# A change to a kernel

A Trainium2 kernel in raw Bass for eight cores. Each change is traced through the code before it is run; then its result is given, and at the end why.

## The inputs

From the reference program:

~~~python
D_MODEL = 1024
BATCH = 1
SEQ = 512
DEPTH = 1
HEAD_DIM = 64
ROPE_THETA = 10000.0
EPS = 1e-6
SWA_Q_HEADS = 8
SWA_KV_HEADS = 2
SWA_WINDOW = 128
SWA_BLOCK = 128
MOBA_HEADS = 8
MOBA_BLOCK = 256
MOBA_TOPK = 3
MOBA_Q_CHUNK = 16
GLA_HEADS = 4
GLA_DK = 64
GLA_DV = 128
GLA_GATE_RANK = 16
GLA_TAU = 16.0
GLA_CHUNK = 64
N_BRANCH = 3
SWA_WIDTH = SWA_Q_HEADS * HEAD_DIM
MOBA_WIDTH = MOBA_HEADS * HEAD_DIM
GLA_WIDTH = GLA_HEADS * GLA_DV
D_FF = -(-8 * D_MODEL // (3 * 256)) * 256
IN_SIZES = (
    SWA_Q_HEADS * HEAD_DIM, SWA_KV_HEADS * HEAD_DIM, SWA_KV_HEADS * HEAD_DIM,
    MOBA_HEADS * HEAD_DIM, MOBA_HEADS * HEAD_DIM, MOBA_HEADS * HEAD_DIM,
    GLA_HEADS * GLA_DK, GLA_HEADS * GLA_DK, GLA_HEADS * GLA_DV,
    GLA_GATE_RANK, GLA_HEADS * GLA_DV,
    N_BRANCH * D_MODEL,
)
D_IN = sum(IN_SIZES)
kernel_name = "hybrid_swa_moba_gla_block"
_drawn_inputs = setup_inputs
def setup_inputs(seed: int = 0) -> dict:
    key = jax.random.key(seed)
    ks = jax.random.split(key, 24)
    f32 = jnp.float32
    nrm = lambda k, shape, scale: jax.random.normal(k, shape, f32) * scale
    gain = lambda k, shape: 1.0 + 0.05 * jax.random.normal(k, shape, f32)
    return {
        "x": nrm(ks[0], (BATCH, SEQ, D_MODEL), 1.0),
        "positions": jnp.broadcast_to(jnp.arange(SEQ, dtype=jnp.int32), (BATCH, SEQ)),
        "attn_norm": gain(ks[1], (DEPTH, D_MODEL)),
        "w_in": nrm(ks[2], (DEPTH, D_MODEL, D_IN), D_MODEL ** -0.5),
        "swa_q_norm": gain(ks[3], (DEPTH, HEAD_DIM)),
        "swa_k_norm": gain(ks[4], (DEPTH, HEAD_DIM)),
        "swa_sinks": nrm(ks[5], (DEPTH, SWA_Q_HEADS), 0.5),
        "moba_q_norm": gain(ks[6], (DEPTH, HEAD_DIM)),
        "moba_k_norm": gain(ks[7], (DEPTH, HEAD_DIM)),
        "gla_w_alpha": nrm(ks[8], (DEPTH, GLA_GATE_RANK, GLA_HEADS * GLA_DK), GLA_GATE_RANK ** -0.5),
        "gla_b_alpha": nrm(ks[9], (DEPTH, GLA_HEADS * GLA_DK), 0.1),
        "gla_out_norm": gain(ks[10], (DEPTH, GLA_DV)),
        "w_branch_swa": nrm(ks[11], (DEPTH, SWA_WIDTH, D_MODEL), SWA_WIDTH ** -0.5),
        "w_branch_moba": nrm(ks[12], (DEPTH, MOBA_WIDTH, D_MODEL), MOBA_WIDTH ** -0.5),
        "w_branch_gla": nrm(ks[13], (DEPTH, GLA_WIDTH, D_MODEL), GLA_WIDTH ** -0.5),
        "w_out": nrm(ks[14], (DEPTH, D_MODEL, D_MODEL), D_MODEL ** -0.5),
        "ffn_norm": gain(ks[15], (DEPTH, D_MODEL)),
        "w_ffn_gate": nrm(ks[16], (DEPTH, D_MODEL, D_FF), D_MODEL ** -0.5),
        "w_ffn_up": nrm(ks[17], (DEPTH, D_MODEL, D_FF), D_MODEL ** -0.5),
        "w_ffn_down": nrm(ks[18], (DEPTH, D_FF, D_MODEL), D_FF ** -0.5),
    }
def setup_inputs(seed=0):
    import zlib
    import numpy as np
    out = dict(_drawn_inputs(seed))
    spreads = {}
    factors = {'swa_q_norm': 8.0,
     'swa_k_norm': 8.0,
     'swa_sinks': 200.0,
     'moba_q_norm': 8.0,
     'moba_k_norm': 8.0,
     'gla_b_alpha': 3.664,
     'gla_out_norm': 2.91}
    for name, (base, spread) in spreads.items():
        noise = np.random.default_rng([zlib.crc32(name.encode()), seed]).standard_normal(out[name].shape)
        drawn = base * np.exp(spread * noise) if base else spread * noise
        out[name] = __import__('jax').numpy.asarray(drawn.astype(out[name].dtype))
    for name, factor in factors.items():
        out[name] = (out[name] * factor).astype(out[name].dtype)
    return out
~~~

## The kernel

This version passes the check below. Parts that the changes do not touch are left out, as marked.

~~~python
from contextlib import ExitStack
import numpy as np
import concourse.bass as bass
from concourse import mybir
F32 = mybir.dt.float32
F32R = mybir.dt.float32r
BF16 = mybir.dt.bfloat16
I32 = mybir.dt.int32
ALU = mybir.AluOpType
ACT = mybir.ActivationFunctionType
AX_X = mybir.AxisListType.X
NCORES = 8
P = 128
D = 1024
S = 512
OWN = S // NCORES
T = S // P
K = D // P
HD = 64
HEADS = 8
KV = 2
PAIRS = HEADS // 2
GH, GDK, GDV = 4, 64, 128
GK = GH * GDK
RANK = 16
F = 2816
FH = F // 2
FK = F // P
WIN = 2 * P
EPS = 1e-6
NEG = -1e30
PAST = S - OWN
C_QA, C_KA, C_VA, C_QB, C_KB, C_VB = 0, 512, 640, 768, 1280, 1792
C_QG, C_KG, C_VG, C_LOW, C_R, C_GATE = 2304, 2560, 2816, 3328, 3344, 3856
KGA_W = GK + RANK
PANELS = [("kga", K, KGA_W, 4, (1, 1, 1, 1, 2, 2)), ("kb", K, 512, 4, 4), ("q", K, 1024, 0, 2), ("gate0", K, 1024, 0, 2),
# ... lines 37 to 40 left out
FW = [512, 512, FH - 1024]
# ... lines 42 to 44 left out
CHUNK = 8192
SLOTS = 13
SCRATCH = 256
MORE_SLOTS = [("rope", ("gate1", 2)), ("keys_T", ("gate1", 4)), ("linear_values", ("gate2", 4)), ("decays", ("gate2", 4)),
              ("first_rests", ("vb", 0)), ("first_rows", ("vb", 0)), ("last_rests", ("vb", K - 1)),
              ("last_rows", ("vb", K - 1)), ("probabilities", ("br2", 2))]
MORE_SLOT = {}
ALL_SLOTS = SLOTS
# ... lines 53 to 55 left out
def pieces(kt, per):
    sizes = per if isinstance(per, tuple) else [min(per, kt - k) for k in range(0, kt, per)]
    first = [sum(sizes[:n]) for n in range(len(sizes))]
    return list(zip(first, sizes))
CHUNKS = []
AT = {}
STEP = {}
DONE = {}
CHUNK_STEP = []
_n = _off = 0
for _name, _kt, _w, _blocks, _per in PANELS:
    _starts = dict(pieces(_kt, _per))
    for _k in range(_kt):
        if _k in _starts:
# ... lines 70 to 72 left out
            _off += P * _cols
        AT[_name, _k] = (len(CHUNKS) - 1, (_k - _first) * _w)
        if _k == _kt - 1 and _blocks:
            for _t in range(_blocks):
                _n += 1
# ... lines 78 to 82 left out
STREAM = _off
KV_STEPS = [(name, k, w) for name, kt, w, blocks, _ in PANELS if blocks for k in range(kt)]
KV_AT = {(name, k): n for n, (name, k, w) in enumerate(KV_STEPS)}
HI_RING = 4
PLACE = []
AT_ONCE = -1
# ... lines 89 to 91 left out
for _i in range(len(CHUNKS)):
    if not _free:
        _free.append((PLACE[_freed][0], _freed))
        _free += [(MORE_SLOT[name], _freed) for name, past in MORE_SLOTS if AT[past][0] == _freed]
        _freed += 1
    _s, _dep = _free.pop(0)
    _uses[_s] += 1
    PLACE.append((_s, _uses[_s], _dep))
HEAD = 16
X_PIECES = [(0, 1), (1, 2), (2, 3), (3, 4), (4, 6), (6, 8)]
X_PIECE = {k: n for n, (a, b) in enumerate(X_PIECES) for k in range(a, b)}
WARM_UP = 8
COLS = [slice(0, 256), slice(256, 512)]
HALVES_ORDER = [0, 1, 4, 5, 2, 3, 6, 7]
SS_Q = T * HEADS
Q_FG, Q_GQ, Q_GKB, Q_GKA, Q_SINK, Q_GLAG, NS = 0, 8, 72, 136, 200, 204, 208
def build_layer(nc, x_head, x_T, x_own, small_in, weights, out):
    ctx = ExitStack()
    with ctx:
        def sem(name):
            return ctx.enter_context(nc.semaphore(name))
        R_RING = 384
        assert nc.sbuf_base <= R_RING, nc.sbuf_base
        R_H = R_RING + SLOTS * CHUNK
        R_WHI = R_H + 2 * K * S * 4
        R_ROPE = R_WHI + HI_RING * 2048
        R_LA = R_ROPE + 8192
        R_KB = R_LA + 8192
        R_VG = R_KB + T * 512 * 4
        R_REST = R_VG + T * 512 * 4
        assert K * S * 2 == CHUNK
        def at(name, shape, dt, offset):
            return nc.alloc_sbuf_tensor_at(name, shape, dt, offset=offset)
        R_VB = R_REST
        R_KGA = R_VB + T * 512 * 4
        R_KT = R_KGA + T * GK * 4
# ... lines 128 to 151 left out
        invf = at("invf", [P, HD // 2], F32, R_LA + 4096 + 2560)
        x_all = at("x_all", [P, HEAD + K * S], F32, R_KB - HEAD * 4)
        xT = x_all[:, HEAD:].rearrange("p (k s) -> p k s", k=K)
        gcol, posi, unseen = x_all[:, 0:K], x_all[:, K:K + T + 1].bitcast(I32), x_all[:, K + T + 1:K + T + 2]
        kb = at("kb", [P, T, HEADS, HD], F32, R_KB)
        vg = at("vg", [P, T, 512], F32, R_VG)
        off = [R_REST]
        def small(name, shape, dt=F32):
            n = 1
            for v in shape[1:]:
                n *= v
            t = at(name, shape, dt, off[0])
            off[0] += -(-n * (2 if dt == BF16 else 4) // 32) * 32
            return t
        vb = small("vb", [P, T, HEADS, HD])
        sq_a = at("sq_a", [P, K // 2, S], F32, R_VB)
        sq_b = at("sq_b", [P, K // 2, S], F32, R_KT)
        la_h = at("la_h", [P, T + 2, GK], F32R, R_VB)
        la_l = at("la_l", [P, T + 2, GK], F32R, R_KT)
        act_f = at("act_f", [P, FH], F32, R_VB)
        th = at("th", [P, 512], F32, R_VB + FH * 4)
        kga = small("kga", [P, T, GK])
        osb = at("osb", [P, 2, GDV], F32, R_KGA)
        osq = at("osq", [P, 2, GDV], F32, R_KGA + 1024)
        ybT = at("ybT", [P, PAIRS, OWN], F32, R_KGA + 1024)
        tg1 = at("tg1", [P, 512], F32, R_KGA + 2048)
        vgo = at("vgo", [OWN, 2, GDV], F32, R_KGA)
        st = at("st", [P, 2, GDV], F32, R_KGA + 1024)
        kT = small("kT", [P, PAIRS, S])
        x_ab = at("x_ab", [P, 512], F32, off[0])
        kva = small("kva", [P, 2, 2 * P])
        R_KAT = off[0]
        kaT = small("kaT", [P, WIN])
        yaT = at("yaT", [P, PAIRS, OWN], F32, R_KAT)
        R_QT = off[0]
        qT = small("qT", [P, PAIRS, P])
        raw_m = at("raw_m", [P, 4, P], F32, R_QT)
        mT = at("mT", [P, K, OWN], F32, R_QT)
        qf = small("qf", [P, 512])
        hO = small("hO", [P, K, OWN])
        qex = small("qex", [P, 2 * GDK])
        qd = small("qd", [P, 2 * GDK])
        decT = small("decT", [P, 4, OWN])
        am = small("am", [P, 2, OWN])
        ctri = small("ctri", [P, OWN])
        R_LOW = off[0]
# ... lines 198 to 201 left out
        R_CTK = off[0]
# ... lines 203 to 213 left out
        mask_w = small("mask_w", [P, WIN], BF16)
        ident = small("ident", [P, P])
        identb = small("identb", [P, P], BF16)
        after_m = small("after_m", [P, P], F32R)
# ... lines 218 to 226 left out
        ry = small("ry", [P, 48])
        ru = small("ru", [P, 48])
        rr = small("rr", [P, 9])
        mx = small("mx", [P, 8])
        den = small("den", [P, 8])
        esk = small("esk", [P, PAIRS])
        tg0 = small("tg0", [P, 512])
        tg = [tg0[:, :], tg1[:, :], tg2[:, :]]
        assert off[0] <= nc.sbuf_top, off[0]
        qn = qf[:, :].rearrange("p (h d) -> p h d", d=HD)
        PS = ctx.enter_context(nc.psum_tensor("PS", [P, 8, 512], F32))
        w_landed = [sem(f"w_landed{s}") for s in range(ALL_SLOTS)]
        xT_landed = [sem(f"xT_landed{n}") for n in range(len(X_PIECES))]
        small_landed = sem("small_landed")
        r_ready, r2_ready = sem("r_ready"), sem("r2_ready")
        own_landed = sem("own_landed")
        out_landed = [sem(f"out_landed{n}") for n in range(2)]
        pe_steps = sem("pe_steps")
        hi_done, lo_done = sem("hi_done"), sem("lo_done")
        act_seq, dve_seq, pool_seq = sem("act_seq"), sem("dve_seq"), sem("pool_seq")
        consts, freqs, ones_set = sem("consts"), sem("freqs"), sem("ones_set")
        x_squared, hT_hi, hT_lo, hO_ready = (sem(n) for n in ("x_squared", "hT_hi", "hT_lo", "hO_ready"))
        sq_added, x_sums = sem("sq_added"), sem("x_sums")
        ang_ready, sin_done, tables_done = sem("ang_ready"), sem("sin_done"), sem("tables_done")
        kga_out, low_T, low_out, z_done, z_read = (sem(n) for n in ("kga_out", "low_T", "low_out", "z_done", "z_read"))
        soft_done, la_ready, la_rounded, la_split = (sem(n) for n in ("soft_done", "la_ready", "la_rounded", "la_split"))
        sums_done, decay_done, qdecay_out = (sem(n) for n in ("sums_done", "decay_done", "qdecay_out"))
        kdec_ready, qdec_ready, dec_T, dec_out = (sem(n) for n in ("kdec_ready", "qdec_ready", "dec_T", "dec_out"))
        kb_out, q_out, kva_out = sem("kb_out"), sem("q_out"), sem("kva_out")
        kb_roped, q_roped, ka_roped = sem("kb_roped"), sem("q_roped"), sem("ka_roped")
        kT_T, kT_out, qT_T, qT_out, kaT_out = (
# ... lines 258 to 275 left out
        BANK = {"q": 0, "gate0": 1, "gate1": 0, "rqg": 4, "gate2": 0, "br0": 4, "br2": 3, "br1": 7, "out": 3,
                "fg0": 4, "fu0": 5, "fg1": 6, "fu1": 7, "fg2": 0, "fu2": 1, "down0": 4, "down1": 5}
        KV_BANK = {"kga": (0, 1, 2, 3), "kb": (4, 5, 6, 7), "kva": (0, 0), "vg": (6, 7, 1, 5), "vb": (6, 7, 1, 5)}
        PM_BANK = (6, 7, 1, 5)
        PMT_BANK = (3, 0, 2, 4)
        PW_BANK = (2, 3)
        T_BANK = (2, 0)
        BANK2 = {"br1": 5, "out": 6}
        def rows_of(i, h):
            half = h if i < 2 else 1 - h
            return slice(half * OWN, (half + 1) * OWN)
        def slot_of(name, k, c0, c1):
            chunk, first = AT[name, k]
            return ring[PLACE[chunk][0]][:, first + c0:first + c1]
        def lo_of(name, k, w):
            chunk, first = AT[name, k]
            return ring_lo[PLACE[chunk][0]][:, first:first + w]
        def landed(engine, name, k):
            chunk, first = AT[name, k]
            if first == 0:
                s, use, _ = PLACE[chunk]
                engine.wait_ge(w_landed[s], 16 * use)
        @block.sync
        def _(sp_):
            def load_xT(n):
                k0, k1 = X_PIECES[n]
                if n == 0:
                    sp_.dma_start(x_all[:, 0:HEAD + S], x_head).then_inc(xT_landed[n], 16)
                else:
                    src = bass.AP(x_T.tensor, (k0 - 1) * P * S, [[(k1 - k0) * S, P], [1, (k1 - k0) * S]])
                    sp_.dma_start(xT[:, k0:k1, :].rearrange("p k s -> p (k s)"), src).then_inc(xT_landed[n], 16)
            load_xT(0)
            for i, (first, cols) in enumerate(CHUNKS):
                s, use, dep = PLACE[i]
                if dep != AT_ONCE:
                    sp_.wait_ge(pe_steps, CHUNK_STEP[dep])
                if dep == AT["vb", 0][0] and PLACE[i - 1][2] != dep:
                    sp_.dma_start(x_ab[:, :], x_own).then_inc(own_landed, 16)
                src = bass.AP(weights.tensor, first, [[cols, P], [1, cols]])
                sp_.dma_start(ring[s][:, 0:cols], src).then_inc(w_landed[s], 16)
                if i + 1 < len(X_PIECES):
                    load_xT(i + 1)
                if i == AT["kb", 0][0]:
                    sp_.dma_start(smalls[:, :], small_in).then_inc(small_landed, 16)
            for n, c in enumerate(COLS):
                sp_.wait_ge(y_final, n + 1)
                sp_.dma_start(out[:, c], x_ab[:, c]).then_inc(out_landed[n], 16)
            for n in range(2):
                sp_.wait_ge(out_landed[n], 16)
        @block.gpsimd
        def _(pool):
            G = nc.gpsimd
            seq = [0]
            def link(ins):
                seq[0] += 1
                ins.then_inc(pool_seq, 1)
                pool.wait_ge(pool_seq, seq[0])
            def keep(tile, op, base, step, mult, fill):
                n = tile.shape[1]
                return G.affine_select(out=tile, in_=tile, compare_op=op, fill=fill, base=base,
                                       pattern=[[step, n]], channel_multiplier=mult)
            link(G.memset(ident[:, :], 0.0))
            G.iota(column[:, :], pattern=[[1, S]], base=0, channel_multiplier=0, allow_small_or_imprecise_dtypes=True)
            keep(ident[:, :], ALU.not_equal, 0, -1, 1, 1.0).then_inc(consts, 1)
            after, own, past = raw_m[:, 0, :], raw_m[:, 1, :], raw_m[:, 3, :]
            G.memset(raw_m[:, 0:3, :], 1.0)
            G.memset(ctri[:, :], 1.0)
# ... lines 343 to 345 left out
            keep(after, ALU.is_gt, 0, -1, 1, 0.0)
            keep(own[:, 0:OWN], ALU.is_gt, 0, -1, 1, 0.0)
            keep(own[:, OWN:P], ALU.is_ge, OWN, 1, -1, 0.0)
            for d in (0, OWN, -OWN):
                link(keep(fold[:, :], ALU.not_equal, d, -1, 1, 1.0))
            link(G.memset(past[0:OWN, :], 1.0))
            link(G.memset(own[OWN:P, 0:OWN], 0.0))
            link(G.memset(own[0:OWN, OWN:P], 0.0))
            for h in range(2):
                link(keep(ctri[h * OWN:(h + 1) * OWN, :], ALU.is_ge, 0, 1, -1, 0.0))
            link(G.tensor_copy(identb[:, :], ident[:, :]))
            for n, m in enumerate((after_m, own_m, ones_r, past_m)):
                G.tensor_copy(m[:, :], raw_m[:, n, :])
            G.tensor_copy(cmask[:, :], ctri[:, :]).then_inc(consts, 1)
            pool.wait_ge(consts, 2)
            pool.wait_ge(xT_landed[0], 16)
            link(G.tensor_scalar(kmask[:, :], column[:, :], unseen, NEG, ALU.is_lt, ALU.mult))
            for h in range(2):
                rows = slice(h * OWN, (h + 1) * OWN)
                link(keep(kmask[rows, PAST:S], ALU.is_ge, 0, -1, 1, NEG))
            link(G.tensor_copy(mask_m[:, :], kmask[:, :]))
            for h in range(2):
                rows = slice(h * OWN, (h + 1) * OWN)
                link(keep(kmask[rows, S - WIN:S], ALU.is_gt, S - WIN - PAST + P, 1, -1, NEG))
            G.tensor_copy(mask_w[:, :], kmask[:, S - WIN:S]).then_inc(consts, 1)
        @block.scalar
        def _(act):
            A = nc.scalar.activation
            seq = [0]
            def link(ins):
                seq[0] += 1
                ins.then_inc(act_seq, 1)
                act.wait_ge(act_seq, seq[0])
            def round_hi(ns):
                for n in ns:
                    name, k, w = KV_STEPS[n]
                    landed(act, name, k)
                    if n >= HI_RING:
                        act.wait_ge(pe_steps, STEP[KV_STEPS[n - HI_RING][:2]])
                    A(whi[n % HI_RING][:, 0:w], slot_of(name, k, 0, w), ACT.Copy).then_inc(hi_done, 1)
            def steps(name):
                return range(KV_AT[name, 0], KV_AT[name, 0] + K)
            act.wait_ge(ones_set, 1)
            A(rr[:, 7:8], ones[:, 0:1], ACT.Copy)
            for k in range(K):
                act.wait_ge(xT_landed[X_PIECE[k]], 16)
                A(hT_h[:, k, :], xT[:, k, :], ACT.Copy, scale=gcol[:, k:k + 1]).then_inc(hT_hi, 1)
                round_hi(steps("kga")[k:k + 1])
            for k in range(K):
                if k % 2 == 0:
                    round_hi(steps("kb")[k // 2:k // 2 + 1])
                sq = sq_a[:, k, :] if k < K // 2 else sq_b[:, k - K // 2, :]
                A(sq, xT[:, k, :], ACT.Square).then_inc(x_squared, 1)
            act.wait_ge(ang_ready, 1)
            A(ang[:, 0:2, :, :], ang[:, 0:2, :, :], ACT.Sin).then_inc(sin_done, 1)
            round_hi(steps("kb")[K // 2:])
            act.wait_ge(r_ready, 1)
            act.wait_ge(hO_ready, 1)
            for t in range(T):
                act.wait_ge(pe_steps, DONE["kb", t])
                A(kb[:, t, :, :], PS[:, KV_BANK["kb"][t], :].rearrange("p (h d) -> p h d", d=HD), ACT.Copy,
                  scale=rr[:, t:t + 1])
                A(kb_sq[:, t, :], PS[:, KV_BANK["kb"][t], :], ACT.Square, scale=rr[:, t:t + 1]).then_inc(kb_out, 1)
            round_hi(steps("kva")[:4])
            act.wait_ge(pe_steps, DONE["q", 0])
            A(qf[:, :], PS[:, 0, :], ACT.Copy, scale=rr[:, 4:5]).then_inc(q_out, 1)
            act.wait_ge(z_read, 1)
            last = A(sp[:, :, :], PS[:, 4:8, 0:GK], ACT.Abs)
            link(last)
            link(A(sp[:, :, :], sp[:, :, :], ACT.Exp, scale=-1.0))
            A(sp[:, :, :], sp[:, :, :], ACT.Ln, bias=1.0).then_inc(soft_done, 1)
            round_hi(steps("kva")[4:])
            act.wait_ge(la_ready, 1)
            A(la_h[:, :, :], la[:, :, :], ACT.Copy).then_inc(la_rounded, 1)
            def gate(b):
                act.wait_ge(pe_steps, DONE[f"gate{b}", 0])
                A(tg[b], PS[:, BANK[f"gate{b}"], :], ACT.Tanh, scale=rr[:, 5:6]).then_inc(gate_out, 1)
            gate(0)
            act.wait_ge(pe_steps, DONE["kva", 1])
            for t in range(2):
                A(kva[:, t, :], PS[:, 0, t * 2 * P:(t + 1) * 2 * P], ACT.Copy,
                  scale=rr[:, T - 2 + t:T - 1 + t]).then_inc(kva_out, 1)
            round_hi(steps("vg")[:4])
# ... lines 429 to 438 left out
            for i in range(PAIRS):
                act.wait_ge(kT_T, i + 1)
                A(kT[:, i, :], PS[:, 2 + i % 2, :], ACT.Copy).then_inc(kT_out, 1)
            act.wait_ge(qT_T, 1)
            A(qT[:, :, :], PS[:, 0, :].rearrange("p (i n) -> p i n", i=PAIRS), ACT.Copy).then_inc(qT_out, 1)
            for t in range(T):
                act.wait_ge(pe_steps, DONE["vg", t])
                A(vg[:, t, :], PS[:, KV_BANK["vg"][t], :], ACT.Copy, scale=rr[:, t:t + 1]).then_inc(vg_out, 1)
            act.wait_ge(kdec_ready, 1)
            act.wait_ge(vg_out, T)
            A(vgo[:, :, :], vg[OWN:P, T - 1, :].rearrange("p (i e v) -> p i e v", e=2, v=GDV)[:, :, 0, :],
              ACT.Copy).then_inc(vgo_out, 1)
            round_hi(steps("vb")[:4])
            for n, i in enumerate((0, 2, 1, 3)):
                act.wait_ge(m_max, n + 1)
# ... lines 454 to 464 left out
            A(pwT[:, 0:2, :, :], PS[:, PW_BANK[0], :].rearrange("p (i t n) -> p i t n", i=2, t=2),
              ACT.Copy).then_inc(pw_out, 1)
            act.wait_ge(y_done, 1)
            A(yaT[:, :, :], PS[:, 4, 0:PAIRS * OWN].rearrange("p (i n) -> p i n", i=PAIRS),
              ACT.Copy).then_inc(y_out, 1)
            act.wait_ge(o_done, 1)
            for t, f in ((osb, ACT.Copy), (osq, ACT.Square)):
# ... lines 472 to 474 left out
            round_hi(steps("vb")[4:6])
# ... lines 476 to 479 left out
            round_hi(steps("vb")[6:])
            for i in (0, 2):
                act.wait_ge(pm_T, i + 1)
                A(pmT[:, i, :, :], PS[:, PMT_BANK[i], :].rearrange("p (t n) -> p t n", t=T), ACT.Copy).then_inc(pm_out, 1)
            for t in range(T):
                act.wait_ge(pe_steps, DONE["vb", t])
                A(vb[:, t, :, :], PS[:, KV_BANK["vb"][t], :].rearrange("p (h d) -> p h d", d=HD), ACT.Copy,
                  scale=rr[:, t:t + 1]).then_inc(vb_out, 1)
            for n in range(2):
                act.wait_ge(m_T, n + 1)
                rows = PS[:, T_BANK[n], 0:4 * OWN].rearrange("p (k h n) -> p k h n", h=2, n=OWN)
                for half in range(2):
                    k = 4 * half + 2 * n
                    A(mT[:, k:k + 2, :], rows[:, :, half, :], ACT.Copy, scale=0.5).then_inc(m_out, 1)
            act.wait_ge(x2_ready, 2)
            A(th[:, :], x_ab[:, :], ACT.Square, accum_out=ss[:, 0:1]).then_inc(x2_sq, 1)
            act.wait_ge(r2_ready, 1)
            for g in range(3):
# ... lines 498 to 502 left out
        def _(dve):
            V = nc.vector
            seq = [0]
            def link(ins):
                seq[0] += 1
                ins.then_inc(dve_seq, 1)
                dve.wait_ge(dve_seq, seq[0])
            FACTOR = 64 / 9
            def mean_square(rows, a, n, scale):
                link(V.tensor_scalar(rv[rows, a:n], ss[rows, a:n], FACTOR * scale, FACTOR * EPS, ALU.mult, ALU.add))
            def rsqrt(rows, a, n):
                v, y, u = rv[rows, a:n], ry[rows, a:n], ru[rows, a:n]
                link(V.tensor_scalar(y.bitcast(I32), v.bitcast(I32), 1, None, ALU.logical_shift_right))
                link(V.tensor_scalar(y.bitcast(I32), y.bitcast(I32), -1.0, float(0x5F3759DF), ALU.mult, ALU.add))
                link(V.tensor_tensor(u, y, y, ALU.mult))
                link(V.scalar_tensor_tensor(u, u, -0.5, v, ALU.mult, ALU.mult))
                link(V.scalar_tensor_tensor(y, u, 1.5, y, ALU.add, ALU.mult))
                link(V.tensor_tensor(u, y, y, ALU.mult))
                link(V.tensor_tensor(u, u, v, ALU.mult))
                link(V.scalar_tensor_tensor(u, u, -10 / 3, u, ALU.add, ALU.mult))
                link(V.scalar_tensor_tensor(y, u, 5.0, y, ALU.add, ALU.mult))
# ... lines 524 to 530 left out
            def split_lo(ns):
                for n in ns:
                    name, k, w = KV_STEPS[n]
                    dve.wait_ge(hi_done, n + 1)
                    V.tensor_tensor(lo_of(name, k, w), slot_of(name, k, 0, w), whi[n % HI_RING][:, 0:w].bitcast(F32),
                                    ALU.subtract).then_inc(lo_done, 1)
            def steps(name):
                return range(KV_AT[name, 0], KV_AT[name, 0] + K)
# ... lines 539 to 581 left out
            def rope(xs, a, b, ct, st_, n, heads, done, at_=0):
                full = [P, n, heads, HD]
                rs = ry[:, at_:at_ + n * heads].rearrange("p (t h) -> p t h", t=n).unsqueeze(3).to_broadcast(full)
                link(V.tensor_tensor(xs, xs, rs, ALU.mult))
                V.tensor_tensor(a, xs, ct.unsqueeze(2).to_broadcast(full), ALU.mult)
                link(V.tensor_tensor(b, xs, st_.unsqueeze(2).to_broadcast(full), ALU.mult))
                V.tensor_tensor(xs[:, :, :, 0:half], a[:, :, :, 0:half], b[:, :, :, half:HD], ALU.add)
                V.tensor_tensor(xs[:, :, :, half:HD], a[:, :, :, half:HD], b[:, :, :, 0:half],
                                ALU.add).then_inc(done, 1)
# ... lines 591 to 623 left out
            split_lo(steps("kva")[:4])
            dve.wait_ge(consts, 3)
            dve.wait_ge(z_done, 1)
            V.tensor_scalar(la[:, 0:T, :], PS[:, 4:8, 0:GK], 0.0, None, ALU.min).then_inc(z_read, 1)
# ... lines 628 to 638 left out
            split_lo(steps("kva")[4:])
            dve.wait_ge(la_rounded, 1)
            V.tensor_tensor(la_l[:, :, :], la[:, :, :], la_h[:, :, :].bitcast(F32), ALU.subtract).then_inc(la_split, 1)
            def rope_keys(n):
                t0 = 2 * n
                rope(kb[:, t0:t0 + 2, :, :], ropa[:, :, :, :], ropb[:, :, :, :], ctk[:, t0:t0 + 2, :],
                     stk[:, t0:t0 + 2, :], 2, HEADS, kb_roped, HEADS * t0)
                dve.wait_ge(kb_roped, n + 1)
# ... lines 647 to 695 left out
            V.tensor_copy(pwT[:, 2:4, :, :],
                          PS[:, PW_BANK[1], :].rearrange("p (i t n) -> p i t n", i=2, t=2)).then_inc(pw_out, 1)
            split_lo(steps("vb")[:4])
            dve.wait_ge(o_out, 1)
            link(V.reduce_sum(ss[:, 0:2], osq[:, :, :], AX_X))
# ... lines 701 to 707 left out
            V.scalar_tensor_tensor(qf[:, :], tg[0], 1.0, PS[:, BANK["br0"], :], ALU.add, ALU.mult).then_inc(br0_read, 1)
            split_lo(steps("vb")[4:])
            for i in (1, 3):
                dve.wait_ge(pm_T, i + 1)
# ... lines 712 to 715 left out
                          .rearrange("p (i n) -> p i n", i=PAIRS)).then_inc(y_out, 1)
            dve.wait_ge(gate_out, 3)
            dve.wait_ge(br0_read, 1)
            dve.wait_ge(pe_steps, DONE["br2", 0])
            link(V.scalar_tensor_tensor(mrg[:, :], tg[2], 1.0, PS[:, BANK["br2"], :], ALU.add, ALU.mult))
            link(V.tensor_tensor(mrg[:, :], mrg[:, :], qf[:, :], ALU.add))
            def half_whole(name, n):
                if n == 0:
                    dve.wait_ge(half_done[name], 1)
                    return PS[:, BANK[name], 0:256]
                dve.wait_ge(pe_steps, DONE[name, 0])
                return PS[:, BANK2[name], 0:256]
            for n, c in enumerate(COLS):
                link(V.scalar_tensor_tensor(qf[:, c], tg[1][:, c], 1.0, half_whole("br1", n), ALU.add, ALU.mult))
                V.tensor_tensor(mrg[:, c], mrg[:, c], qf[:, c], ALU.add).then_inc(merged, 1)
            dve.wait_ge(own_landed, 16)
            dve.wait_ge(m_T, 2)
            for n, c in enumerate(COLS):
                V.tensor_tensor(x_ab[:, c], x_ab[:, c], half_whole("out", n), ALU.add).then_inc(x2_ready, 1)
                dve.wait_ge(h2_T, n + 1)
                rows = PS[:, T_BANK[n], 0:4 * OWN].rearrange("p (k h n) -> p k h n", h=2, n=OWN)
                for half in range(2):
                    k = 4 * half + 2 * n
                    V.tensor_tensor(hO[:, k:k + 2, :], rows[:, :, half, :],
                                    sm[:, Q_FG + k:Q_FG + k + 2].unsqueeze(2).to_broadcast([P, 2, OWN]),
                                    ALU.mult).then_inc(h2_out, 1)
            dve.wait_ge(x2_sum, 1)
            link(V.tensor_scalar(rv[:, 0:1], PS[:, 1, 0:1], FACTOR / D, FACTOR * EPS, ALU.mult, ALU.add))
            rsqrt(every, 0, 1)
            V.tensor_scalar(rr[:, 7:8], ry[:, 0:1], 0.5, None, ALU.mult)
            V.scalar_tensor_tensor(rr[:, 8:9], ry[:, 0:1], 0.5, ry[:, 0:1], ALU.mult, ALU.mult).then_inc(r2_ready, 1)
# ... lines 747 to 762 left out
            for n, c in enumerate(COLS):
                dve.wait_ge(pe_steps, DONE[f"down{n}", 0])
                V.tensor_tensor(x_ab[:, c], x_ab[:, c], PS[:, BANK[f"down{n}"], 0:256], ALU.add).then_inc(y_final, 1)
        @block.tensor
        def _(pe):
            mm = nc.tensor.matmul
            tr = nc.tensor.transpose
            def kv_panel(name, blocks, free=None, before=None, rows_hi=None, rows_lo=None):
                w = next(p[2] for p in PANELS if p[0] == name)
                shared = len(blocks) == 2
                for k in range(K):
                    n = KV_AT[name, k]
                    if before:
                        before(k)
                    def product(j, part):
                        rows = slice(blocks[j] * P, (blocks[j] + 1) * P)
                        c0 = j * w if shared else 0
                        weights_ = lo_of(name, k, w) if part == 2 else whi[n % HI_RING][:, 0:w]
                        return mm(PS[:, KV_BANK[name][j], c0:c0 + w], (hT_l if part == 1 else hT_h)[:, k, rows], weights_,
                                  start=k == 0 and part == 0 and not (shared and j), stop=k == K - 1 and part == 2,
                                  skip_group_check=shared)
                    def wait_for(part):
                        if part == 0:
                            pe.wait_ge(hi_done, n + 1)
                            if rows_hi:
                                pe.wait_ge(rows_hi, k + 1)
                        if part == 1 and rows_lo:
                            pe.wait_ge(rows_lo, k + 1)
                        if part == 2:
                            pe.wait_ge(lo_done, n + 1)
                    if k < K - 1 and not (k == 0 and free):
                        for part in range(3):
                            wait_for(part)
                            for j in range(len(blocks)):
                                last = product(j, part)
                        last.then_inc(pe_steps, 1)
                        continue
                    for part in range(3):
                        wait_for(part)
                    for j in range(len(blocks)):
                        if k == 0:
                            free(j)
                        for part in range(3):
                            last = product(j, part)
                        if k == K - 1:
                            last.then_inc(pe_steps, 1)
                    if k == 0:
                        last.then_inc(pe_steps, 1)
            def pair_panel(name, rowsT, free=None, kt=K, ready=None, ks=None):
                w = next(p[2] for p in PANELS if p[0] == name)
                a = w // 2
                for k in ks or range(kt):
                    landed(pe, name, k)
                    if k == 0 and free:
                        free()
                    if ready:
                        ready(k)
                    lhs = rowsT[:, k, :]
                    mm(PS[0:OWN, BANK[name], 0:a], lhs, slot_of(name, k, 0, a), start=k == 0, stop=k == kt - 1)
                    mm(PS[OWN:P, BANK[name], 0:a], lhs, slot_of(name, k, a, w), start=k == 0,
                       stop=k == kt - 1).then_inc(pe_steps, 1)
            def half_panel(name, rowsT, n, ks, kt=K, ready=None):
                for k in ks:
                    landed(pe, name, k)
                    if ready:
                        ready(k)
                    lhs, bank = rowsT[:, k, :], BANK2[name] if n else BANK[name]
                    mm(PS[0:OWN, bank, 0:256], lhs, slot_of(name, k, 256 * n, 256 * n + 256), start=k == 0, stop=k == kt - 1)
                    last = mm(PS[OWN:P, bank, 0:256], lhs, slot_of(name, k, 512 + 256 * n, 768 + 256 * n), start=k == 0,
                              stop=k == kt - 1)
                    if n:
                        last.then_inc(pe_steps, 1)
                    elif k == kt - 1:
                        last.then_inc(half_done[name], 1)
            pe.wait_ge(ones_set, 1)
            for _ in range(WARM_UP):
                mm(PS[:, 7, 0:P], ones[:, :], ones[:, :], start=True, stop=True)
            kv_panel("kga", range(T), rows_hi=hT_hi, rows_lo=hT_lo)
            def sums_of_squares(k):
                if k != 5:
                    return
                pe.wait_ge(sq_added, 1)
                for t in range(T):
                    mm(PS[:, 0, KGA_W + t:KGA_W + t + 1], sq_a[:, 0, t * P:(t + 1) * P], ones[:, 0:1], start=True,
                       stop=True)
                for h in range(2):
                    last = mm(PS[h * OWN:(h + 1) * OWN, 0, KGA_W + T:KGA_W + T + 1], sq_a[:, 0, PAST:S], ones[:, 0:1],
                              start=True, stop=True)
                last.then_inc(x_sums, 1)
            kv_panel("kb", range(T), None, sums_of_squares)
            pe.wait_ge(kga_out, T + 1)
            pe.wait_ge(consts, 1)
            tr(PS[:, 1, 0:P], low[:, :, :].rearrange("p t r -> p (t r)"), ident[:, :]).then_inc(low_T, 1)
            pe.wait_ge(hO_ready, 1)
            pair_panel("q", hO)
            pe.wait_ge(low_out, 1)
            pe.wait_ge(small_landed, 16)
            pe.wait_ge(kb_out, T)
            for t in range(T):
                r = slice(32 * t, 32 * t + 32)
                last = mm(PS[:, 4 + t, 0:GK], alT[r, :], wal[r, :], start=True, stop=True)
            last.then_inc(z_done, 1)
            pair_panel("gate0", hO)
            kv_panel("kva", (T - 2, T - 1), lambda j: pe.wait_ge(q_out, 1))
            pair_panel("rqg", hO, free=lambda: pe.wait_ge(soft_done, 1))
            pe.wait_ge(la_split, 1)
            for t, terms in enumerate([[(after_m, 0), (ones_r, T + 1)], [(after_m, 1), (ones_r, T)],
                                       [(after_m, 2), (past_m, 3)], [(own_m, 3)]]):
                parts = [(m, part[:, u, :]) for m, u in terms for part in (la_h, la_l)]
                for n, (m, rows) in enumerate(parts):
# ... lines 873 to 876 left out
            def keys_T(pairs):
                pe.wait_ge(kb_roped, 2)
                for i in pairs:
                    if i < 2:
                        pe.wait_ge(decay_done, 1)
                    else:
                        pe.wait_ge(kT_out, i - 1)
                    for t in range(T):
                        last = tr(PS[:, 2 + i % 2, t * P:(t + 1) * P], kb[:, t, 2 * i:2 * i + 2, :]
                                  .rearrange("p h d -> p (h d)"), ident[:, :])
                    last.then_inc(kT_T, 1)
            def queries_T():
                pe.wait_ge(q_roped, 1)
                pe.wait_ge(kva_out, 2)
                for i in range(PAIRS):
                    last = tr(PS[:, 0, i * P:(i + 1) * P], qf[:, i * P:(i + 1) * P], ident[:, :])
                last.then_inc(qT_T, 1)
            def beside_linear_values(k):
                if k == 4:
                    keys_T((0, 1))
                if k == 5:
                    keys_T((2, 3))
                if k == 6:
                    queries_T()
            def linear_values_free(j):
                if j == 2:
                    pe.wait_ge(gate_out, 1)
                if j == 3:
                    pe.wait_ge(qdecay_out, 1)
            kv_panel("vg", range(T), linear_values_free, beside_linear_values)
            pair_panel("gate1", hO, free=lambda: pe.wait_ge(qT_out, 1), ks=range(0, 2))
            pe.wait_ge(r_read, 1)
            pe.wait_ge(ka_roped, 1)
            for t in range(2):
                tr(PS[:, 4, t * P:(t + 1) * P], kva[:, t, 0:P], ident[:, :])
            pe.wait_ge(qdec_ready, 1)
            pe.wait_ge(kdec_ready, 1)
# ... lines 914 to 918 left out
            pair_panel("gate1", hO, ks=range(2, 4))
            pe.wait_ge(consts, 3)
            pe.wait_ge(kT_out, PAIRS)
            pe.wait_ge(vg_out, T)
# ... lines 923 to 931 left out
            def window(i):
                return PS[:, PW_BANK[i // 2], (i % 2) * WIN:(i % 2 + 1) * WIN]
# ... lines 934 to 959 left out
            for i in range(PAIRS):
# ... lines 961 to 964 left out
                if i % 2:
                    last.then_inc(pw_T, 1)
            pair_panel("gate2", hO, free=lambda: pe.wait_ge(gate_out, 2), ks=range(0, 4))
            pe.wait_ge(pw_out, 2)
            pe.wait_ge(a_out, 1)
# ... lines 970 to 977 left out
            def own_out(h):
                return PS[(h // 2) * OWN:(h // 2 + 1) * OWN, 2 + h % 2, 0:GDV]
# ... lines 980 to 987 left out
            pair_panel("gate2", hO, ks=range(4, K))
            pair_panel("br0", yaT, kt=4, free=lambda: pe.wait_ge(y_out, 1))
            def probabilities_T(i):
                pe.wait_ge(m_probs, i + 1)
                for t in range(T):
                    last = tr(PS[:, PMT_BANK[i], t * P:(t + 1) * P], pm[:, i, t * P:(t + 1) * P], ident[:, :])
                last.then_inc(pm_T, 1)
            def beside_values(k):
# ... lines 996 to 1008 left out
                if k == 6:
                    pe.wait_ge(br0_read, 1)
                    probabilities_T(3)
            kv_panel("vb", range(T), lambda j: pe.wait_ge(m_exp, PAIRS), beside_values)
            pe.wait_ge(pm_out, PAIRS)
            pair_panel("br2", ycT, kt=4, ks=range(0, 2))
# ... lines 1015 to 1025 left out
            def rows_T(src, bank, n, c0=0, first=0):
                for j in range(first, n):
                    last = tr(PS[:, bank, j * P:(j + 1) * P], src[:, c0 + j * P:c0 + (j + 1) * P], ident[:, :])
                return last
            def merged_T(n):
                pe.wait_ge(merged, n + 1)
                rows_T(mrg, T_BANK[n], 2, 256 * n).then_inc(m_T, 1)
            def second_T(n):
                pe.wait_ge(x2_ready, n + 1)
                rows_T(x_ab, T_BANK[n], 2, 256 * n).then_inc(h2_T, 1)
            half_panel("br1", ybT, 0, range(0, 4), kt=4)
            half_panel("br1", ybT, 1, range(0, 2), kt=4)
# ... lines 1038 to 1051 left out
            def hidden_T(g):
                pe.wait_ge(f_ready, g + 1)
                if g == 2:
                    pe.wait_ge(f_out, 1)
                rows_T(act_f, 2 + g % 2, FW[g] // P, 512 * g).then_inc(f_T, 1)
            def second_ready(k):
                if k == 0:
                    pe.wait_ge(h2_out, 2)
                if k == 1:
                    second_T(1)
                if k == 4:
                    pe.wait_ge(h2_out, 4)
# ... lines 1064 to 1069 left out
            pair_panel("fu1", hO_halves)
            pair_panel("fg2", hO_halves)
            hidden_T(1)
            pair_panel("fu2", hO_halves)
            def hidden_ready(k):
                if k == 0:
                    pe.wait_ge(f_out, 1)
                if k == 8:
                    hidden_T(2)
                    pe.wait_ge(f_out, 2)
                if k == 16:
                    pe.wait_ge(f_out, 3)
            pair_panel("down0", OrderedRows(aT, DOWN_ORDER), kt=FK, ready=hidden_ready)
            pair_panel("down1", OrderedRows(aT, DOWN_ORDER), kt=FK)
class OrderedRows:
    def __init__(self, tile, order):
        self.tile, self.order = tile, order
    def __getitem__(self, key):
        return self.tile[key[0], self.order[key[1]], key[2]]
DOWN_ORDER = [h * 11 + j for g in (range(0, 4), range(4, 8), range(8, 11)) for h in range(2) for j in g]
def head_order(w):
    return w.reshape(-1, 2, PAIRS, HD).transpose(0, 2, 1, 3).reshape(-1, HEADS * HD)
def stream(w_in, branches, w_out, w_gate, w_up, w_down):
    cols = lambda a, n: w_in[:, a:a + n]
    panel = {
        "kga": np.concatenate([cols(C_KG, GK), cols(C_LOW, RANK)], 1),
        "kb": head_order(cols(C_KB, 512)),
        "q": np.concatenate([head_order(cols(C_QA, 512)), head_order(cols(C_QB, 512))], 1),
        "kva": cols(C_KA, 2 * P),
        "vg": cols(C_VG, 512),
        "rqg": np.concatenate([cols(a + h * n, n) for h in range(2) for a, n in ((C_R, 2 * GDV), (C_QG, 2 * GDK))], 1),
        "vb": head_order(cols(C_VB, 512)),
        "out": w_out.reshape(K, P, D)[HALVES_ORDER].reshape(D, D),
            }
    for b in range(3):
        panel[f"gate{b}"] = cols(C_GATE + b * D, D)
        w = branches[b]
        panel[f"br{b}"] = w if b == 2 else w.reshape(2, PAIRS, HD, D).transpose(1, 0, 2, 3).reshape(512, D)
    c = 0
    for g, w in enumerate(FW):
        for n, m in (("fg", w_gate), ("fu", w_up)):
            rows = m.reshape(K, P, F)[HALVES_ORDER].reshape(D, F)
            panel[f"{n}{g}"] = np.concatenate([rows[:, c:c + w], rows[:, FH + c:FH + c + w]], 1)
        c += w
    rows = w_down.reshape(FK, P, D)[DOWN_ORDER].reshape(F, D)
    for n, c in enumerate(COLS):
        panel[f"down{n}"] = np.concatenate([rows[:, c], rows[:, 512 + c.start:512 + c.stop]], 1)
    parts = []
    for name, kt, w, _, per in PANELS:
        for k, n in pieces(kt, per):
            parts.append(panel[name][k * P:(k + n) * P].reshape(n, P, w).transpose(1, 0, 2).reshape(-1))
    return np.concatenate(parts)
def build_program():
    nc = bass.Bass("TRN2", target_bir_lowering=False, dynamic_dma_scratch_size=SCRATCH)
    def arg(name, shape, dt=F32, kind="ExternalInput"):
        return nc.dram_tensor(name, shape, dt, kind=kind).ap()
    build_layer(nc, arg("in_x_head", [P, HEAD + S]), arg("in_x_T", [(K - 1) * P * S]), arg("in_x_own", [P, 512]),
                arg("in_small", [P, NS + GK]), arg("in_weights", [STREAM]), arg("out", [P, 512], kind="ExternalOutput"))
    return nc
def kernel(x, positions, attn_norm, w_in, swa_q_norm, swa_k_norm, swa_sinks, moba_q_norm, moba_k_norm,
           gla_w_alpha, gla_b_alpha, gla_out_norm, w_branch_swa, w_branch_moba, w_branch_gla, w_out,
           ffn_norm, w_ffn_gate, w_ffn_up, w_ffn_down):
    from concourse.bass_utils import run_bass_kernel_spmd
    a = lambda v: np.ascontiguousarray(np.asarray(v))
    rows = lambda v, n: np.repeat(a(v).reshape(1, -1), n, 0)
    x, positions = a(x)[0], a(positions)[0]
    weights = stream(a(w_in)[0], [a(w_branch_swa)[0], a(w_branch_moba)[0], a(w_branch_gla)[0]], a(w_out)[0],
                     a(w_ffn_gate)[0], a(w_ffn_up)[0], a(w_ffn_down)[0])
    halves = lambda v: np.repeat(a(v).reshape(2, -1), OWN, 0)
    sinks = halves(swa_sinks)
    sinks[:, 2:] = sinks[::-1, 2:]
    packed = np.concatenate([
        a(ffn_norm).reshape(K, P).T, np.concatenate([rows(swa_q_norm, OWN), rows(moba_q_norm, OWN)], 0),
        rows(moba_k_norm, P), rows(swa_k_norm, P), sinks, a(gla_out_norm).reshape(P, 1),
        np.zeros((P, 3), np.float32)], 1)
    w_alpha = np.zeros((T, 32, GK), np.float32)
    w_alpha[:, 0] = a(gla_b_alpha)[0]
    w_alpha[:, 32 - RANK:] = a(gla_w_alpha)[0]
    w_alpha = w_alpha.reshape(P, GK)
    x_padded = np.concatenate([np.zeros((PAST, D), x.dtype), x], 0)
    pos_padded = np.concatenate([np.zeros((PAST,), positions.dtype), positions], 0)
    maps = []
    for c in range(NCORES):
        own = slice(c * OWN, (c + 1) * OWN)
        seen = slice(c * OWN, c * OWN + S)
        pos = np.concatenate([pos_padded[seen].reshape(T, P), np.tile(positions[own], 2).reshape(1, P)], 0)
        x_T = x_padded[seen].T.reshape(K, P, S)
        head = np.concatenate([a(attn_norm).reshape(K, P).T, a(pos.T).astype(np.int32).view(np.float32),
                               np.full((P, HEAD - K - T - 1), PAST - c * OWN, np.float32), x_T[0]], 1)
        pieces = [x_T[k0:k1].transpose(1, 0, 2).reshape(-1) for k0, k1 in X_PIECES[1:]]
        maps.append({
            "in_x_head": a(head), "in_x_T": np.concatenate(pieces),
            "in_x_own": a(x[own].reshape(OWN, 2, 512).transpose(1, 0, 2).reshape(P, 512)),
            "in_small": np.concatenate([packed, w_alpha], 1), "in_weights": weights})
    res = run_bass_kernel_spmd(build_program(), maps, core_ids=list(range(NCORES)))
    out = np.empty((1, S, D), np.float32)
    for c in range(NCORES):
        out[0, c * OWN:(c + 1) * OWN] = res.results[c]["out"].reshape(2, OWN, 512).transpose(1, 0, 2).reshape(OWN, D)
    return out
~~~

## The check

Each version is built for the chip and then run in the instruction-level simulator with its race detector on. The run must end, and the outputs must be finite and agree with the reference within bounds. A version can fail by a data race, a semaphore race, a deadlock, NaN or inf, wrong values, a read of memory that it has not written, or a refusal by the build. The simulator fills memory that was never written with NaN and refuses most reads of bytes that still belong to an earlier tile.

## Change 1, to the kernel above

~~~diff
--- before.py
+++ after.py
@@ -105,7 +105,7 @@
 HALVES_ORDER = [0, 1, 4, 5, 2, 3, 6, 7]
 SS_Q = T * HEADS
 Q_FG, Q_GQ, Q_GKB, Q_GKA, Q_SINK, Q_GLAG, NS = 0, 8, 72, 136, 200, 204, 208
-def build_layer(nc, x_head, x_T, x_own, small_in, weights, out):
+def build_layer(nc, x_head, x_T, small_in, weights, out):
     ctx = ExitStack()
     with ctx:
         def sem(name):
@@ -178,8 +178,8 @@
         vgo = at("vgo", [OWN, 2, GDV], F32, R_KGA)
         st = at("st", [P, 2, GDV], F32, R_KGA + 1024)
         kT = small("kT", [P, PAIRS, S])
-        x_ab = at("x_ab", [P, 512], F32, off[0])
-        kva = small("kva", [P, 2, 2 * P])
+        kva = at("kva", [P, 2, 2 * P], F32, R_VB + 6144)
+        x_ab = small("x_ab", [P, 512])
         R_KAT = off[0]
         kaT = small("kaT", [P, WIN])
         yaT = at("yaT", [P, PAIRS, OWN], F32, R_KAT)
@@ -239,7 +239,7 @@
         xT_landed = [sem(f"xT_landed{n}") for n in range(len(X_PIECES))]
         small_landed = sem("small_landed")
         r_ready, r2_ready = sem("r_ready"), sem("r2_ready")
-        own_landed = sem("own_landed")
+        x_own_T, x_own_out = sem("x_own_T"), sem("x_own_out")
         out_landed = [sem(f"out_landed{n}") for n in range(2)]
         pe_steps = sem("pe_steps")
         hi_done, lo_done = sem("hi_done"), sem("lo_done")
@@ -309,8 +309,6 @@
                 s, use, dep = PLACE[i]
                 if dep != AT_ONCE:
                     sp_.wait_ge(pe_steps, CHUNK_STEP[dep])
-                if dep == AT["vb", 0][0] and PLACE[i - 1][2] != dep:
-                    sp_.dma_start(x_ab[:, :], x_own).then_inc(own_landed, 16)
                 src = bass.AP(weights.tensor, first, [[cols, P], [1, cols]])
                 sp_.dma_start(ring[s][:, 0:cols], src).then_inc(w_landed[s], 16)
                 if i + 1 < len(X_PIECES):
@@ -392,6 +390,9 @@
                 A(hT_h[:, k, :], xT[:, k, :], ACT.Copy, scale=gcol[:, k:k + 1]).then_inc(hT_hi, 1)
                 round_hi(steps("kga")[k:k + 1])
             for k in range(K):
+                if k == 4:
+                    act.wait_ge(x_own_T, 1)
+                    A(x_ab[:, :].rearrange("p (j n) -> p j n", j=4), PS[:, 0:4, 3 * P:4 * P], ACT.Copy).then_inc(x_own_out, 1)
                 if k % 2 == 0:
                     round_hi(steps("kb")[k // 2:k // 2 + 1])
                 sq = sq_a[:, k, :] if k < K // 2 else sq_b[:, k - K // 2, :]
@@ -728,7 +729,7 @@
             for n, c in enumerate(COLS):
                 link(V.scalar_tensor_tensor(qf[:, c], tg[1][:, c], 1.0, half_whole("br1", n), ALU.add, ALU.mult))
                 V.tensor_tensor(mrg[:, c], mrg[:, c], qf[:, c], ALU.add).then_inc(merged, 1)
-            dve.wait_ge(own_landed, 16)
+            dve.wait_ge(x_own_out, 1)
             dve.wait_ge(m_T, 2)
             for n, c in enumerate(COLS):
                 V.tensor_tensor(x_ab[:, c], x_ab[:, c], half_whole("out", n), ALU.add).then_inc(x2_ready, 1)
@@ -838,9 +839,18 @@
             for _ in range(WARM_UP):
                 mm(PS[:, 7, 0:P], ones[:, :], ones[:, :], start=True, stop=True)
             kv_panel("kga", range(T), rows_hi=hT_hi, rows_lo=hT_lo)
+            def own_rows_T():
+                pe.wait_ge(consts, 1)
+                for j in range(4):
+                    tr(PS[:, j, 3 * P:4 * P], xT[:, 4 + j, PAST - OWN:S], ident[:, :])
+                    last = tr(PS[0:OWN, j, 3 * P:4 * P], xT[:, j, PAST:S], ident[:, :])
+                last.then_inc(x_own_T, 1)
             def sums_of_squares(k):
+                if k == 0:
+                    own_rows_T()
                 if k != 5:
                     return
+                pe.wait_ge(x_own_out, 1)
                 pe.wait_ge(sq_added, 1)
                 for t in range(T):
                     mm(PS[:, 0, KGA_W + t:KGA_W + t + 1], sq_a[:, 0, t * P:(t + 1) * P], ones[:, 0:1], start=True,
@@ -1123,7 +1133,7 @@
     nc = bass.Bass("TRN2", target_bir_lowering=False, dynamic_dma_scratch_size=SCRATCH)
     def arg(name, shape, dt=F32, kind="ExternalInput"):
         return nc.dram_tensor(name, shape, dt, kind=kind).ap()
-    build_layer(nc, arg("in_x_head", [P, HEAD + S]), arg("in_x_T", [(K - 1) * P * S]), arg("in_x_own", [P, 512]),
+    build_layer(nc, arg("in_x_head", [P, HEAD + S]), arg("in_x_T", [(K - 1) * P * S]),
                 arg("in_small", [P, NS + GK]), arg("in_weights", [STREAM]), arg("out", [P, 512], kind="ExternalOutput"))
     return nc
 def kernel(x, positions, attn_norm, w_in, swa_q_norm, swa_k_norm, swa_sinks, moba_q_norm, moba_k_norm,
@@ -1159,7 +1169,6 @@
         pieces = [x_T[k0:k1].transpose(1, 0, 2).reshape(-1) for k0, k1 in X_PIECES[1:]]
         maps.append({
             "in_x_head": a(head), "in_x_T": np.concatenate(pieces),
-            "in_x_own": a(x[own].reshape(OWN, 2, 512).transpose(1, 0, 2).reshape(P, 512)),
             "in_small": np.concatenate([packed, w_alpha], 1), "in_weights": weights})
     res = run_bass_kernel_spmd(build_program(), maps, core_ids=list(range(NCORES)))
     out = np.empty((1, S, D), np.float32)
~~~

### Trace

1. Hunks in order.
 - `build_layer` loses the `x_own` argument.
 - `kva` moves to `R_VB + 6144`; `x_ab` takes the old `kva` place through `small`.
 - `own_landed` goes; `x_own_T` and `x_own_out` come.
 - The sync queue loses the DMA into `x_ab`.
 - ScalarE, at k = 4 of the squares loop, waits on `x_own_T` and copies PS banks 0 to 3, columns 384:512, into `x_ab`.
 - VectorE waits on `x_own_out` instead of `own_landed`.
 - TensorE gains `own_rows_T` at k = 0 of `kb`, and a wait on `x_own_out` at k = 5.
 - `arg("in_x_own", ...)` and its map entry go.

2. Names and arguments. The call passes head, x_T, small, weights, out, which matches the new signature. The only printed uses of `own_landed` are its declaration, one increment and one wait, and all three are removed. The removed `if` guarded only the DMA, so weight loads keep their own wait.

3. Does the transposed data equal the old `x_own`? The host gave rows 0:64 features 0:512 and rows 64:128 features 512:1024 of the own tokens. Own tokens are columns `PAST:S` = 448:512 of `xT`.
 - j = 0: `tr(PS[:, 0, 384:512], xT[:, 4, 384:512], ident)` puts token 384+r in row r, so rows 64:128 hold tokens 448..511 of features 512..639. Rows 0:64 hold other tokens.
 - Then `tr(PS[0:OWN, 0, 384:512], xT[:, 0, 448:512], ident)` overwrites rows 0:64 with own tokens, features 0..127.
 - j = 2: blocks 6 and 2. j = 3: blocks 7 and 3, giving features 896..1023 and 384..511.

 The copy maps bank j to `x_ab` columns 128j to 128j+127, which is the old layout. `hT_h` is a separate scaled tile, so `xT` still holds unscaled x. Values agree.

4. Legality. Input [128, 64] goes to output [64, 128] with a [128, 128] identity; all are fp32, and both outputs start at partition 0. The ScalarE read is [P, 4, 128] from PSUM with matching [P, 4, 128] output, the same kind of multi-bank read as `PS[:, 4:8, 0:GK]`. Operands are legal.

5. Do the transposes spoil the `kga` sums in the same banks? `kga` uses columns 0:272; the transposes use 384:512. The Trainium skill's PSUM page says a first-matmul flag clears the bits of the whole bank in the written quadrants but leaves data alone. The four `kga` groups ended at k = 7 with `stop`, and TensorE writes land in issue order, so no later `kga` matmul accumulates. The second transpose's overwrite of rows 0:64 follows the first on the same engine. Data stays intact.

6. Are the `xT` reads ordered after their loads? TensorE has no direct `xT_landed` wait. In `kga`, though, `pe.wait_ge(rows_hi, k + 1)` reaches 8, and each `hT_hi` increment comes from a ScalarE instruction issued after `act.wait_ge(xT_landed[X_PIECE[k]], 16)`. All eight blocks are covered. `ident` is covered by `consts` ≥ 1, whose first increment is on the `keep(ident...)` itself. The next increment sits on `cmask`, behind many waited links.

7. What later overwrites `xT`? `kb` shares those bytes, and ScalarE writes it after `DONE["kb", t]`, an increment on matmuls issued after the transposes. `vg` comes later still. Closed by that wait.

8. PSUM conflict, ScalarE against TensorE. After `x_own_T`, TensorE works on `kb` in banks 4 to 7 through k = 4. The next printed writes to banks 0 to 3 are the sums at k = 5, now behind `pe.wait_ge(x_own_out, 1)`. `tr(PS[:, 1, 0:P]...)` comes after that.

9. PSUM conflict with whoever evacuates `kga`: could that engine be reading banks 0 to 3 during the transposes? The evacuation is in left-out lines, `kga_out` reaching T+1. ScalarE's printed early code has none, so VectorE is likely the reader. The keys must carry the row scale `rr`, which needs `x_sums`, and `last.then_inc(x_sums, 1)` comes after both `x_own_T` and the `x_own_out` wait. A raw evacuation before the sums would collide, but no printed line shows one. This stays a residual doubt.

10. Deadlock? ScalarE at k = 4 has rounded `kb` 0 and 1 (n = 8, 9) and squared k = 0..3. It waits for TensorE to finish `kga` k = 7.
 - That needs `hi_done` 8, already given in the first loop, and `hT_lo` and `lo_done` 8 from VectorE.
 - VectorE would have to block on something that ScalarE issues after the copy, such as the rounding of `kb` 2 or a fifth square, before finishing the `kga` rests for a cycle to form. That order is in left-out lines.
 - Even before the change, k = 6 rounded `kb` 3 (n = 11), which waits for `STEP["kga", 7]`, so squares 7 and 8 already followed the end of `kga`.

 After the transposes TensorE takes `kb` 0 and 1, then waits for `hi_done` 11, which ScalarE gives at once after its copy. At k = 5, the `x_own_out` wait is met because the copy precedes the `kb` 2 rounding in ScalarE's program. No printed cycle.

11. New place of `kva`: 2·256·4 = 2048 bytes, at R_VB+6144 to R_VB+8192, the last quarter of `vb`.
 - `la_h` is 6·256·4 = 6144 bytes and ends exactly where `kva` begins, so its reads by the decay matmuls are untouched.
 - `sq_a[:, 3]` lies on those bytes. Its adders finish before `sq_added`, TensorE waits for that at `kb` k = 5, and ScalarE writes `kva` after `DONE["kva", 1]`. Ordered.
 - `vb` is written over it after `DONE["vb", t]`. The `vb` panel follows `br0`, whose `free` waits `y_out`, which follows `y_done`; the window products using `kva` values come before that. VectorE's rope of `kva` ends at `ka_roped`, awaited by TensorE earlier still.
 - `th` (R_VB+5632 to 7680) is written after `x2_ready`, long after.

 Tiles in the left-out declarations might share the bytes; nothing printed does.

12. New place of `x_ab`: it starts at R_KT + 8192, just past `kT`, `sq_b` (8192 bytes) and `la_l` (6144). `kva` and then the old `x_ab` already occupied those bytes through the end. The new need is from the k = 4 copy until `kva` was formerly written, a stretch in which printed aliases do not reach them. `small` advances by the same 2048 bytes, so the total is unchanged.

13. Readers of `x_ab`: VectorE after `x_own_out` ≥ 1, `second_T` after `x2_ready`, the output DMA after `y_final`. All 128 rows and 512 columns are written by the one copy. Each new semaphore has one increment, so no wait is ambiguous.

14. Weighing. No printed fault remains. The riskiest new access is the transposes into banks that hold unevacuated `kga` sums. It is closed by disjoint columns, finished groups and the `x_own_out` wait before `x_sums`, given that evacuation uses `rr`. Second is `kva` inside `vb`, closed by the 6144-byte end of `la_h` and by `DONE["vb", t]`. A pass is expected, with a data race in left-out code the main alternative.

Verdict before the run: it passes the check (chance of passing: 80 in 100).

### Result

The version passed the check.

## Why change 1 passed

A near version failed with a data race:

~~~text
PsumBankConflict: PSUM bank conflict (core 0): PE WRITE(PS) and the earlier Activation READ(PS) both use PSUM bank 0, partitions 0-31, and nothing orders them: the earlier instruction is Activation instruction #35 and engine PE is only synchronized with Activation instructions through #31.
Prior Instruction I-473 : ACT Activation out=[dt.float32@x_ab_129_set:[[512, 128], [1, 512]]] in=[dt.float32@PS_set+384:[[4096, 128], [512, 4], [1, 128]], 0, 1, 0] func=ActivationFunctionType.Copy  update:S[x_own_out]++1
[cut]
~~~

From that version to this one:

~~~diff
--- before.py
+++ after.py
@@ -391,4 +391,7 @@
                 round_hi(steps("kga")[k:k + 1])
             for k in range(K):
+                if k == 4:
+                    act.wait_ge(x_own_T, 1)
+                    A(x_ab[:, :].rearrange("p (j n) -> p j n", j=4), PS[:, 0:4, 3 * P:4 * P], ACT.Copy).then_inc(x_own_out, 1)
                 if k % 2 == 0:
                     round_hi(steps("kb")[k // 2:k // 2 + 1])
@@ -398,6 +401,4 @@
             A(ang[:, 0:2, :, :], ang[:, 0:2, :, :], ACT.Sin).then_inc(sin_done, 1)
             round_hi(steps("kb")[K // 2:])
-            act.wait_ge(x_own_T, 1)
-            A(x_ab[:, :].rearrange("p (j n) -> p j n", j=4), PS[:, 0:4, 3 * P:4 * P], ACT.Copy).then_inc(x_own_out, 1)
             act.wait_ge(r_ready, 1)
             act.wait_ge(hO_ready, 1)
@@ -846,8 +847,9 @@
                 last.then_inc(x_own_T, 1)
             def sums_of_squares(k):
-                if k == 1:
+                if k == 0:
                     own_rows_T()
                 if k != 5:
                     return
+                pe.wait_ge(x_own_out, 1)
                 pe.wait_ge(sq_added, 1)
                 for t in range(T):
@@ -863,5 +865,5 @@
             tr(PS[:, 1, 0:P], low[:, :, :].rearrange("p t r -> p (t r)"), ident[:, :]).then_inc(low_T, 1)
             pe.wait_ge(hO_ready, 1)
-            pair_panel("q", hO, free=lambda: pe.wait_ge(x_own_out, 1))
+            pair_panel("q", hO)
             pe.wait_ge(low_out, 1)
             pe.wait_ge(small_landed, 16)
~~~

The likeliest place to break was PSUM bank 0. ScalarE reads `PS[:, 0:4, 3 * P:4 * P]`, while TensorE's sums at `kb` k = 5 write bank 0 from column `KGA_W` = 272. The columns differ, but the PSUM page forbids two engines on one bank and quadrant at once, and the message names the same kind of conflict by bank and partitions.

`pe.wait_ge(x_own_out, 1)`, placed before those sums, orders the two.

The near version waited for `x_own_out` only in the `free` of `q`, after the whole `kb` panel. Counting ScalarE's printed instructions there gives 1 + 16 + 12 + Sin + 4 roundings, so the copy is #35. The rounding of `kb` 4 is #31, and its `hi_done` is the last one TensorE has awaited when `before(5)` runs. The message's numbers therefore point to the sums as the PE write, though it prints no second instruction.

In the passing version the copy stands before the rounding of `kb` 2, and TensorE has waited for that rounding by the end of its `kb` 2 step. The explicit wait states the order directly. It creates no printed cycle: the copy needs only `x_own_T`, and those transposes are issued before any `kb` product.

The trace in hindsight. The forecast was right. Step 8 decided it: it named the next write to banks 0 to 3, the sums at k = 5, and the wait in front of them. Step 10 found no printed cycle behind that wait. Step 13's list of readers leaves out ScalarE's `ACT.Square` of `x_ab`, which waits for `x2_ready` and so is ordered too.

Step 9 rested on the left-out `kga` evacuation and guessed that it needs `rr`. Steps 10 and 11 also leaned on left-out VectorE lines, for the order of its early work and for the adders behind `sq_added`. The pass settles that the simulator met no conflict, cycle or overlap there. It does not confirm the guess about who evacuates `kga`, or when, and it says nothing about the chip.

To carry over. When an added copy reads PSUM banks whose other columns TensorE writes again later, find TensorE's next write to each of those banks, and check that a wait for the copy stands before that write rather than before a later panel.
